# A change to a kernel

A Trainium2 kernel in raw Bass. Each change is traced through the code before it is run; then its result is given, and at the end why.

## The inputs

From the reference program:

~~~python
D_MODEL = 1024
BATCH = 1
SEQ = 512
DEPTH = 1
ATT_HEADS = 8
ATT_KV_HEADS = 2
ATT_GROUP = ATT_HEADS // ATT_KV_HEADS
HEAD_DIM = 64
WINDOW = 128
BLOCK = 128
ATT_Q = ATT_HEADS * HEAD_DIM
ATT_KV = ATT_KV_HEADS * HEAD_DIM
RWKV_HEADS = 8
RWKV_HEAD = 64
RWKV_DIM = RWKV_HEADS * RWKV_HEAD
DECAY_LORA = 64
ICLR_LORA = 64
GATE_LORA = 128
N_DIR = 2
GN_EPS = 64e-5
N_BRANCH = 2
N_EXPERTS = 16
EXPERT_FF = 2048
CAPACITY = 2
RMS_EPS = 1e-6
SHIFT_DIM = 3 * RWKV_DIM + N_DIR * DECAY_LORA + N_DIR * ICLR_LORA + GATE_LORA
GATE_DIM = N_BRANCH * D_MODEL
IN_DIM = ATT_Q + 2 * ATT_KV + SHIFT_DIM + GATE_DIM
IN_OFFSETS = (ATT_Q, ATT_Q + ATT_KV, ATT_Q + 2 * ATT_KV, ATT_Q + 2 * ATT_KV + SHIFT_DIM)
RWKV_OFFSETS = (RWKV_DIM, 2 * RWKV_DIM, 3 * RWKV_DIM,
                3 * RWKV_DIM + N_DIR * DECAY_LORA,
                3 * RWKV_DIM + N_DIR * (DECAY_LORA + ICLR_LORA))
kernel_name = "hybrid_swa_rwkv7_ecmoe_adaln"
F32 = jnp.float32
~~~

The reference program's inputs, by name, type and shape:

~~~text
x: float32 [1, 512, 1024]
c: float32 [1, 1024]
norm1_g: float32 [1, 1024]
norm2_g: float32 [1, 1024]
ada_w: float32 [1, 1024, 6144]
ada_b: float32 [1, 6144]
w_in: float32 [1, 1024, 4736]
attn_sink: float32 [1, 8]
shift_mu: float32 [1, 2, 1920]
decay_w0: float32 [1, 2, 512]
decay_w2: float32 [1, 2, 64, 512]
iclr_a0: float32 [1, 2, 512]
iclr_a2: float32 [1, 2, 64, 512]
gate_g2: float32 [1, 128, 512]
k_k: float32 [1, 512]
k_a: float32 [1, 512]
r_k: float32 [1, 8, 64]
lnx_g: float32 [1, 512]
lnx_b: float32 [1, 512]
w_br_attn: float32 [1, 512, 1024]
w_br_rwkv: float32 [1, 512, 1024]
w_out: float32 [1, 1024, 1024]
router_w: float32 [1, 1024, 16]
exp_w_gate: float32 [1, 16, 1024, 2048]
exp_w_up: float32 [1, 16, 1024, 2048]
exp_w_down: float32 [1, 16, 2048, 1024]
final_g: float32 [1024]
~~~

## The kernel

This version passes the check below. Parts that the changes do not touch are left out, as marked.

~~~python
from contextlib import ExitStack
import concourse.bass as bass
from concourse import mybir
P = 128
D, T = 1024, 512
KC = D // P
TT = T // P
HEADS, KV_HEADS, HD = 8, 2, 64
WINDOW = 128
RH, RN = 8, 64
CH = RH * RN
PAIRS = RH // 2
DIRS = 2
CHUNK = 64
STEPS = T // CHUNK
SUB = 16
LORA = 64
FEAT = 3 * CH + 2 * DIRS * LORA + 128
FB = FEAT // P
QB = HEADS * HD // P
RAWB = QB + 2 + FB
GATEB = 2 * D // P
GATE_COL = RAWB * P
NE, FF = 16, 2048
SLOTS = 2 * T // NE
EPAIRS = NE // 2
FBLK = FF // P
RING = 12
PER_PAIR = 2 * 24
GN_EPS, RMS_EPS = 64e-5, 1e-6
NEG = -1e30
KB = 256
ALU = mybir.AluOpType
ACT = mybir.ActivationFunctionType
AX = mybir.AxisListType
F32 = mybir.dt.float32
MU0, MU1, W0, A0, KKC, KAC, RKC, LG, LB, N1, CC = 0, 15, 30, 38, 46, 50, 54, 58, 62, 66, 74
NPAR = 82
class Signal:
    def __init__(self, sem):
        self.sem, self.n = sem, 0
    def step(self, eng, ins):
        self.n += 1
        ins.then_inc(self.sem, 1)
        eng.wait_ge(self.sem, self.n)
def hybrid_layer(nc, x, c, norm1_g, norm2_g, ada_w, ada_b, w_in, attn_sink, shift_mu, decay_w0,
# ... lines 47 to 49 left out
    with ctx:
        def sb(name, cols, rows=P):
            return ctx.enter_context(nc.sbuf_tensor(name, [rows, cols], F32))[:, :]
        sems = {}
        def sem(name):
            if name not in sems:
                sems[name] = ctx.enter_context(nc.semaphore(name))
            return sems[name]
        mod_rows = nc.dram_tensor("mod_rows", (32, P), F32, kind="Internal").ap()
        gate_pre = nc.dram_tensor("gate_pre", (GATEB * P, T), F32, kind="Internal").ap()
        rank_rows = nc.dram_tensor("rank_rows", (NE, T), F32, kind="Internal").ap()
        gate_rows = nc.dram_tensor("gate_rows", (NE, T), F32, kind="Internal").ap()
        arena = sb("arena", 196 * KB)
        def at(kb, cols):
            return arena[:, int(kb * KB):int(kb * KB) + cols]
        ident = sb("ident", P)
        head_ones = sb("head_ones", P)
# ... lines 67 to 78 left out
        pcol = sb("pcol", NPAR)
# ... lines 80 to 83 left out
        mu_rest = sb("mu_rest", FB)
        one_minus_ka = sb("one_minus_ka", PAIRS)
        sinks = sb("sinks", HEADS)
        stat = sb("stat", 48)
        att_stat = sb("att_stat", 6 * HEADS)
        Pc = sb("Pc", STEPS * DIRS * PAIRS)
        LW, A_, KD, LC, E_ = (at(o, 16 * KB) for o in (0, 16, 32, 48, 64))
        hT = at(80, 16 * KB)
        attT, GG, BON = at(96, 8 * KB), at(104, 8 * KB), at(112, 8 * KB)
        Vt, Rt, Kt, KKt = at(120, 8 * KB), at(128, 8 * KB), at(136, 8 * KB), at(144, 8 * KB)
        X0 = 152
        x_in = LW
        raw = at(80 - 2 * RAWB, RAWB * T)
        ada_ring = [at(120 + 8 * s, 8 * KB) for s in range(4)]
        ada_acc = at(X0, 24 * KB)
        w_grp = [at(16, 16 * KB), at(96, 16 * KB)]
        par_rows, adab_rows, mod_rows_sb = at(X0 + 24, P), at(X0 + 25, P), at(X0 + 26, P)
        wd_t, ad_t, gd_t = (at(X0 + 24 + 2 * n, T) for n in range(3))
        w2_sb, a2_sb, g2_sb = (at(X0 + 30 + 2 * n, T) for n in range(3))
        kpad = at(X0, 2 * T)
# ... lines 104 to 106 left out
        o_nat = at(X0 + 18, T)
        q_scaled = at(112, QB * T)
        w_gate_ring = [at(66, 8 * KB), at(172, 8 * KB), at(180, 8 * KB)]
        gate_stage = [at(74 + 2 * n, T) for n in range(3)]
        names = ["al_bd", "be_bd", "ka_bd", "v_bd", "be_nat", "ka_nat", "v_natp", "AkT", "Qs",
                 "D1", "D1T", "Fm", "Pt", "D2", "D2T"]
        place = {"al_bd": X0, "be_bd": X0 + 4, "ka_bd": X0 + 8, "v_bd": X0 + 12}
# ... lines 114 to 121 left out
        def four(ap):
            return ap.rearrange("p (d m t) -> p d m t", d=DIRS, m=PAIRS)
        def bd(ap):
            return ap.rearrange("p (d m t) -> p d m t", d=DIRS, m=PAIRS)
        def by(ap, n):
            return ap.rearrange("p (n t) -> p n t", n=n)
        gates = at(128, 32 * KB)
        wba, wbr = at(80, 16 * KB), at(64, 16 * KB)
        wo = at(0, 32 * KB)
        rwT = at(32, 8 * KB)
# ... lines 132 to 134 left out
        x2 = at(96, 16 * KB)
        h2 = at(112, 16 * KB)
        macc = at(128, 16 * KB)
        s2b, sh2b, gt1b, gt2b = (at(144 + 4 * n, D) for n in range(4))
        n2b = at(176, D)
        h2T = at(176, 16 * KB)
# ... lines 141 to 151 left out
        router_sb = at(140, KC * NE)
        top8 = sb("top8", 8, NE)
        rankT = sb("rankT", TT * NE)
        psum = ctx.enter_context(nc.psum_tensor("psum", [P, 8 * 512], F32))[:, :]
        def bank(b):
            return psum[:, b * 512:(b + 1) * 512]
        def gates_out(eng):
            for b in range(3):
                eng.wait_ge(sem(f"gate_out{b}"), 16 * len(range(b, GATEB, 3)))
        def mod_columns(pe, lo, hi):
            pe.wait_ge(sem("ada_used"), KC if hi <= 16 else 3 * KC)
            pe.wait_ge(sem("pcol_ready"), 2)
            for b in range(lo, hi):
                ins = nc.tensor.matmul(psum[:, 256 + b:257 + b], ada_acc[:, b * P:(b + 1) * P],
                                       ones_col[:, 0:1], start=True, stop=True)
            ins.then_inc(sem("mod_mm"), 1)
        def shifted(f):
            if f < 12:
                return by((Rt, Kt, Vt)[f // 4], 4)[:, f % 4, :]
            return (wd_t, ad_t, gd_t)[f - 12]
# ... lines 172 to 177 left out
        def scan_bank(name, d):
            return bank(2 * products[name] + d)
        def scan_made(eng, i, name, d):
            which, names = ("scan_copies", copies) if name in copies else ("scan_vecs", vecs)
            eng.wait_ge(sem(which), 2 * len(names) * i + 2 * names.index(name) + d + 1)
        def scan_product(eng, i, name, d):
            eng.wait_ge(sem("scan_mm"), 2 * len(p_names) * (i + 1) + 2 * p_names.index(name) + d + 1)
# ... lines 185 to 187 left out
        def _(sp):
# ... lines 189 to 203 left out
            def ada_piece(n):
                if n >= 4:
                    sp.wait_ge(sem("ada_used"), n - 3)
                load(ada_ring[n % 4], ada_w[0, (n % KC) * P:(n % KC + 1) * P,
                                            (n // KC) * 2048:(n // KC + 1) * 2048], f"ada_in{n % 4}")
# ... lines 209 to 228 left out
            sp.wait_ge(sem("shift_done"), FB)
# ... lines 230 to 239 left out
                sp.wait_ge(sem("gate_raw"), idx + 1)
                load(gate_pre[idx * P:(idx + 1) * P, :], gate_stage[idx % 3], f"gate_out{idx % 3}")
            sp.wait_ge(sem("gate_mm"), GATEB)
            load(by(wba, 4), w_br_attn[0].rearrange("(k p) n -> p k n", p=P), "wbr_in")
            gates_out(sp)
            sp.wait_ge(sem("scan_done"), 1)
            load(by(gates, GATEB), gate_pre.rearrange("(g p) t -> p g t", p=P), "gates_in")
# ... lines 247 to 249 left out
            def expert_chunk(i, j):
                kind, k, e = j // 16, (j % 16) // 2, j % 2
                if kind < 2:
                    w = exp_w_up if kind else exp_w_gate
                    src = w[0, bass.ds(2 * i + e, 1), k * P:(k + 1) * P, :].rearrange("o p n -> p (o n)")
                    load(ring[j % RING], src, f"ring{j % RING}_in")
                else:
                    src = exp_w_down[0, bass.ds(2 * i + e, 1), 2 * k * P:(2 * k + 2) * P, :] \
                        .rearrange("o (b p) n -> p (o b) n", p=P)
                    load(by(ring[j % RING], 2), src, f"ring{j % RING}_in")
# ... lines 260 to 262 left out
            sp.wait_ge(sem("mod_rows_out"), 16)
# ... lines 264 to 276 left out
            sp.wait_ge(sem("h2_ready"), TT)
# ... lines 278 to 283 left out
            def pair_rows(i):
                for e in range(2):
                    for dst, src in ((rank_b, rank_rows), (gate_b, gate_rows)):
                        load(dst[e * SLOTS:(e + 1) * SLOTS, :],
                             src[bass.ds(2 * i + e, 1), :].partition_broadcast(SLOTS), "pair_rows_in")
# ... lines 289 to 308 left out
        def _(pool):
            order = Signal(sem("pool_order"))
            s = lambda ins: order.step(pool, ins)
            def select(o, i, pattern, base, cm, fill, op=ALU.is_ge):
                s(nc.gpsimd.affine_select(out=o, in_=i, compare_op=op, fill=fill, base=base,
                                          pattern=pattern, channel_multiplier=cm))
# ... lines 315 to 355 left out
            for h in range(2):
                s(nc.gpsimd.iota(slot_col[h * 64:(h + 1) * 64, :], [[0, 1]], base=0, channel_multiplier=1,
                                 allow_small_or_imprecise_dtypes=True))
            pool.wait_ge(sem("dist_abs"), 1)
            select(neg_dist, neg_dist, [[1, 3 * P]], 0, -1, NEG)
            select(neg_dist, neg_dist, [[-1, 3 * P]], 2 * P, 1, NEG)
            pool.sem_inc(sem("consts_ready"), 1)
            pool.wait_ge(sem("prep_done"), 1)
            halves = half_sel.unsqueeze(1).unsqueeze(3).broadcast_to([P, PAIRS, 2, CHUNK])
            token = lambda i, d: bass.ds(pool.snap(i * CHUNK if d == 0 else (STEPS - 1) * CHUNK - i * CHUNK), CHUNK)
            ar = alrho.rearrange("p (d m w t) -> p d m w t", d=DIRS, m=PAIRS, w=2)
            with pool.Fori(0, STEPS) as i:
                toks = [token(i, d) for d in range(DIRS)]
                def spread(n, one, d):
                    return nc.gpsimd.tensor_tensor(
                        bd(tile[n])[:, d].rearrange("p m (h t) -> p m h t", h=2),
                        one.unsqueeze(2).broadcast_to([P, PAIRS, 2, CHUNK]), halves, ALU.mult)
# ... lines 373 to 386 left out
        def _(pe):
# ... lines 388 to 398 left out
                    pe.wait_ge(sem("proj_bank_free"), 1)
# ... lines 400 to 403 left out
            def project(dst_sem, grp, lhs, idx, mod8, free):
                pe.wait_ge(sem("proj_bank_free"), free)
                for k in range(KC):
                    ins = mm(bank(mod8), lhs(k), by(hT, KC)[:, k, :], start=(k == 0), stop=(k == KC - 1))
                ins.then_inc(sem(dst_sem), 1)
            def plain(g, j):
                return lambda k: by(w_grp[g], KC)[:, k, j * P:(j + 1) * P]
            pe.wait_ge(sem("proj_bank_free"), KC)
# ... lines 412 to 422 left out
            pe.wait_ge(sem("proj_bank_free"), KC + RAWB)
# ... lines 424 to 472 left out
                def transpose_probs(h):
                    n = q * HEADS + h
                    pe.wait_ge(sem("probs_ready"), n + 1)
                    if n >= 2:
                        pe.wait_ge(sem("pT_ready"), n - 1)
                    for j in range(hi - lo):
                        ins = nc.tensor.transpose(bank(4 + n % 2)[:, j * P:(j + 1) * P],
                                                  p_all.rearrange("p (h t) -> p h t", h=HEADS)[:, h, j * P:(j + 1) * P], ident)
                    ins.then_inc(sem("pT_mm"), 1)
# ... lines 482 to 502 left out
            pe.wait_ge(sem("attT_ready"), TT)
            pe.wait_ge(sem("kk_sq"), 1)
            for m in range(PAIRS):
                mm(bank(m), head_ones, by(E_[:, 0:8 * KB], PAIRS)[:, m, :], start=True, stop=True) \
                    .then_inc(sem("kk_mm"), 1)
            pe.wait_ge(sem("bonus_in"), 1)
            for m in range(PAIRS):
                mm(bank(4 + m), head_ones, by(E_[:, 8 * KB:16 * KB], PAIRS)[:, m, :], start=True, stop=True) \
                    .then_inc(sem("bonus_mm"), 1)
            B = {n: bd(t) for n, t in tile.items()}
            S_bd = bd(state)
            ar = alrho.rearrange("p (d m x) -> p d m x", d=DIRS, m=PAIRS)
            Q = tile["Qs"].rearrange("p (d w m t) -> p w d m t", w=2, d=DIRS, m=PAIRS)
            pe.sem_inc(sem("scan_mm"), 2 * len(p_names))
            with pe.Fori(0, STEPS) as i:
                def product(name, waits, terms, width=P, signal=True, first=True, last=True):
                    for d in range(DIRS):
                        for w in waits:
# ... lines 521 to 531 left out
                def transposed(name, waits, src):
                    for d in range(DIRS):
                        for w in waits:
                            scan_made(pe, i, w, d) if w != "state_ready" else pe.wait_ge(sem(w), 2 * i + d + 1)
                        for m in range(PAIRS):
                            ins = nc.tensor.transpose(scan_bank(name, d)[:, m * P:(m + 1) * P],
                                                      B[src][:, d, m, :], ident)
                        ins.then_inc(sem("scan_mm"), 1)
                def t_(n):
                    return lambda d, m: B[n][:, d, m, :]
# ... lines 542 to 574 left out
            for m in range(PAIRS):
                mm(bank(4 + m), head_ones, by(yT[:, 8 * KB:16 * KB], PAIRS)[:, m, :], start=True, stop=True) \
                    .then_inc(sem("gn_var_mm"), 1)
            pe.wait_ge(sem("wbr_in"), 32)
            pe.wait_ge(sem("rwT_ready"), 1)
            pe.wait_ge(sem("gn_centred"), 1)
            pe.wait_ge(sem("gn_vare"), PAIRS)
            for m in range(KC):
                if m >= 4:
                    pe.wait_ge(sem("mixT_ready"), m - 3)
                for n, (w, src) in enumerate(((wba, attT), (wbr, rwT))):
                    for k in range(4):
                        ins = mm(bank(2 * (m % 4) + n), by(w, 4)[:, k, m * P:(m + 1) * P],
                                 by(src, 4)[:, k, :], start=(k == 0), stop=(k == 3))
                ins.then_inc(sem("mix_mm"), 1)
            pe.wait_ge(sem("wo_in"), 16)
            pe.wait_ge(sem("mixT_ready"), KC)
            for t in range(TT):
                for n in range(2):
                    for k in range(KC):
                        ins = mm(bank(2 * t + n), by(mixT, KC)[:, k, t * P:(t + 1) * P],
                                 by(wo, KC)[:, k, n * 512:(n + 1) * 512], start=(k == 0), stop=(k == KC - 1))
                ins.then_inc(sem("out_mm"), 1)
            pe.wait_ge(sem("h2_ready"), TT)
            for k in range(KC):
                if k >= 4:
                    pe.wait_ge(sem("h2T_ready"), k - 3)
                for t in range(TT):
                    ins = nc.tensor.transpose(bank(k % 4)[:, t * P:(t + 1) * P],
                                              by(h2, TT)[:, t, k * P:(k + 1) * P], ident)
                ins.then_inc(sem("h2T_mm"), 1)
            pe.wait_ge(sem("h2T_ready"), KC)
            pe.wait_ge(sem("rows_in"), 80)
            for t in range(TT):
                for k in range(KC):
                    ins = mm(bank(4 + t)[:, 0:NE], by(h2T, KC)[:, k, t * P:(t + 1) * P],
                             by(router_sb, KC)[:, k, :], start=(k == 0), stop=(k == KC - 1))
            ins.then_inc(sem("router_mm"), 1)
            pe.wait_ge(sem("aff_ready"), 1)
            for t in range(TT):
                ins = nc.tensor.transpose(bank(0)[0:NE, t * P:(t + 1) * P], by(aff, TT)[:, t, :], ident)
# ... lines 616 to 666 left out
        def _(act):
# ... lines 668 to 683 left out
            for idx in range(4):
                act.wait_ge(sem("proj_mm"), idx + 1)
                fn(rawb[:, idx, :], bank(idx), ACT.Copy).then_inc(sem("proj_bank_free"), 1)
            with act.Fori(0, 2) as it:
                for j in range(8):
                    act.wait_ge(sem("proj_mm"), 8 * it + 4 + j + 1)
                    fn(raw[:, bass.ds(8 * T * it + (4 + j) * T, T)], bank((4 + j) % 8), ACT.Copy) \
                        .then_inc(sem("proj_bank_free"), 1)
            act.wait_ge(sem("proj_mm"), 21)
            fn(rawb[:, 20, :], bank(4), ACT.Copy).then_inc(sem("proj_bank_free"), 1)
            act.wait_ge(sem("ada_used"), 3 * KC)
            act.wait_ge(sem("mu_ready"), 1)
            act.wait_ge(sem("mod_rows_out"), 16)
            act.wait_ge(sem("proj_bank_free"), KC + RAWB)
            for f in range(FB):
                fn(shifted(f), rawb[:, QB + 2 + f, :], ACT.Copy, scale=mu_rest[:, f:f + 1]) \
                    .then_inc(sem("shift_0"), 1)
            act.wait_ge(sem("shift_done"), FB)
            fn(wd_t, wd_t, ACT.Tanh).then_inc(sem("lora_x"), 1)
            fn(gd_t, gd_t, ACT.Sigmoid).then_inc(sem("lora_x"), 1)
# ... lines 704 to 719 left out
            def gate_out(idx):
                act.wait_ge(sem("gate_mm"), idx + 1)
                if idx >= 3:
                    act.wait_ge(sem(f"gate_out{idx % 3}"), 16 * (idx // 3))
                fn(gate_stage[idx % 3], bank(2 + idx % 2), ACT.Copy).then_inc(sem("gate_raw"), 1)
            act.wait_ge(sem("lora_mm"), 20)
            for q in range(TT):
# ... lines 727 to 737 left out
                fn(by(attT, 4)[:, :, q * P:(q + 1) * P], by(bank(7), 4), ACT.Copy) \
                    .then_inc(sem("attT_ready"), 1)
            act.wait_ge(sem("kk_raw"), 1)
            gates_out(act)
            fn(E_[:, 0:8 * KB], KKt, ACT.Square).then_inc(sem("kk_sq"), 1)
            for m in range(PAIRS):
                act.wait_ge(sem("kk_mm"), m + 1)
                fn(by(E_[:, 0:8 * KB], PAIRS)[:, m, :], bank(m), ACT.Sqrt).then_inc(sem("kk_norm"), 1)
            act.wait_ge(sem("bonus_mm"), 4)
            act.wait_ge(sem("kk_done"), 1)
            fn(E_, LC, ACT.Exp).then_inc(sem("exp_lc"), 1)
            fn(LW, LW, ACT.Exp).then_inc(sem("exp_lcw"), 1)
            act.wait_ge(sem("exp_lc"), 1)
            fn(LC, LC, ACT.Exp, scale=-1.0).then_inc(sem("exp_neg"), 1)
            act.sem_inc(sem("y_free"), 2)
            yv = four(yT)
            B = {n: bd(t) for n, t in tile.items()}
            with act.Fori(0, STEPS) as i:
                def copy_out(name, dst):
                    for d in range(DIRS):
                        scan_product(act, i, name, d)
                        fn(B[dst][:, d], by(scan_bank(name, d), PAIRS), ACT.Copy).then_inc(sem("scan_copies"), 1)
# ... lines 760 to 770 left out
                for d in range(DIRS):
                    tok = bass.ds(i * CHUNK if d == 0 else (STEPS - 1) * CHUNK - i * CHUNK, CHUNK)
                    scan_product(act, i, "Y", d)
                    fn(yv[:, d, :, tok], by(scan_bank("Y", d)[:, 0:PAIRS * CHUNK], PAIRS), ACT.Copy) \
                        .then_inc(sem("y_free"), 1)
            act.wait_ge(sem("gn_centred"), 1)
            fn(yT[:, 8 * KB:16 * KB], yT[:, 0:8 * KB], ACT.Square).then_inc(sem("gn_sq"), 1)
            act.wait_ge(sem("gn_vare"), 4)
            fn(gn_tmp, gn_tmp, ACT.Sqrt).then_inc(sem("gn_std"), 1)
            act.wait_ge(sem("gates_in"), 16)
            for n in range(4):
                g = gates[:, n * 2048:(n + 1) * 2048]
                fn(g, g, ACT.Sigmoid).then_inc(sem("gate_ready"), 1)
            for t in range(TT):
                act.wait_ge(sem("x2_ready"), t + 1)
                fn(at(180, D), by(x2, TT)[:, t, :], ACT.Square, accum_out=stat[:, 8 + t:9 + t]) \
                    .then_inc(sem("x2_sq"), 1)
                act.wait_ge(sem("x2_sq"), t + 1)
            act.wait_ge(sem("x2_ms"), 1)
            fn(stat[:, 16:20], stat[:, 12:16], ACT.Sqrt).then_inc(sem("x2_rms"), 1)
            act.wait_ge(sem("h2_ready"), TT)
            for k in range(KC):
                act.wait_ge(sem("h2T_mm"), k + 1)
                fn(by(h2T, KC)[:, k, :], bank(k % 4), ACT.Copy).then_inc(sem("h2T_ready"), 1)
            act.wait_ge(sem("lg_ready"), 1)
            fn(affs, affs, ACT.Exp).then_inc(sem("aff_exp"), 1)
            act.wait_ge(sem("affT_mm"), 1)
            fn(affT, bank(0)[0:NE, :], ACT.Copy).then_inc(sem("affT_ready"), 1)
            with act.Fori(0, EPAIRS) as i:
                for g in range(2):
                    act.wait_ge(sem("xe_mm"), 2 * i + g + 1)
                    fn(xeT[:, g * 512:(g + 1) * 512], bank(g), ACT.Copy).then_inc(sem("xe_ready"), 1)
                act.wait_ge(sem("ring_used"), PER_PAIR * i + 16)
                for n in range(4):
# ... lines 805 to 818 left out
        def _(dve):
# ... lines 820 to 822 left out
            dve.wait_ge(sem("params_T"), 2)
            v.tensor_copy(pcol, psum[:, 0:NPAR]).then_inc(sem("pcol_ready"), 1)
            v.tensor_copy(adab, psum[:, 128:176]).then_inc(sem("pcol_ready"), 1)
            dve.wait_ge(sem("pcol_ready"), 2)
            s(v.tensor_tensor(mu_rest, pcol[:, MU0:MU0 + FB], pcol[:, MU1:MU1 + FB], ALU.add))
            v.tensor_scalar(mu_rest, mu_rest, -1.0, 1.0, ALU.mult, ALU.add).then_inc(sem("mu_ready"), 1)
            s(v.tensor_scalar(one_minus_ka, pcol[:, KAC:KAC + 4], -1.0, 1.0, ALU.mult, ALU.add))
            dve.wait_ge(sem("sig_c"), 1)
            s(v.tensor_tensor(cond, pcol[:, CC:CC + KC], stat[:, 0:KC], ALU.mult))
# ... lines 832 to 835 left out
            def ada(n):
                dve.wait_ge(sem(f"ada_in{n % 4}"), 16 * (n // 4 + 1))
                k, part = n % KC, ada_acc[:, (n // KC) * 2048:(n // KC + 1) * 2048]
                if k == 0:
                    ins = v.tensor_scalar(part, ada_ring[n % 4], cond[:, 0:1], None, ALU.mult)
                else:
                    dve.wait_ge(sem("ada_used"), n)
                    ins = v.scalar_tensor_tensor(part, ada_ring[n % 4], cond[:, k:k + 1], part, ALU.mult, ALU.add)
                ins.then_inc(sem("ada_used"), 1)
            def rstd(src, ms_sem, rms_sem, base):
                v.tensor_scalar(stat[:, base + 4:base + 8], stat[:, base:base + 4], 1.0 / D, RMS_EPS,
                                ALU.mult, ALU.add).then_inc(sem(ms_sem), 1)
                dve.wait_ge(sem(rms_sem), 1)
                return v.reciprocal(stat[:, base + 12:base + 16], stat[:, base + 8:base + 12])
# ... lines 850 to 860 left out
            for k in range(KC):
                dve.wait_ge(sem("xT"), k + 1)
                v.tensor_scalar(by(hT, KC)[:, k, :], bank(k % 7 + 1), s1[:, k:k + 1], modT[:, k:k + 1],
                                ALU.mult, ALU.add).then_inc(sem("proj_bank_free"), 1)
            for n in range(KC, 3 * KC):
                ada(n)
            dve.sem_inc(sem("w2_free"), 1)
            dve.wait_ge(sem("mod_mm"), 2)
            v.tensor_tensor(modT[:, 16:48], psum[:, 272:304], adab[:, 16:48], ALU.add) \
                .then_inc(sem("modT_ready"), 1)
            dve.wait_ge(sem("modR"), 1)
            v.tensor_copy(mod_rows_sb[0:32, :], bank(1)[0:32, 0:P]).then_inc(sem("mod_rows_ready"), 1)
            rawb = by(raw, RAWB)
            for f in [12, 13, 14] + list(range(12)):
                dve.wait_ge(sem("shift_0"), FB)
                p = rawb[:, QB + 2 + f, :]
                o = shifted(f)
                s(v.scalar_tensor_tensor(o[:, 1:T], p[:, 0:T - 1], pcol[:, MU0 + f:MU0 + f + 1], o[:, 1:T],
                                         ALU.mult, ALU.add))
                v.scalar_tensor_tensor(o[:, 0:T - 1], p[:, 1:T], pcol[:, MU1 + f:MU1 + f + 1], o[:, 0:T - 1],
                                       ALU.mult, ALU.add).then_inc(sem("shift_done"), 1)
            dve.wait_ge(sem("mod_mm"), 2)
            q_all = raw[:, 0:QB * T]
            v.tensor_scalar(q_scaled, q_all, HD ** -0.5, None, ALU.mult).then_inc(sem("kpad_ready"), 1)
            dve.wait_ge(sem("consts_ready"), 1)
            for h in range(2):
# ... lines 887 to 947 left out
                    .then_inc(sem("o_ready"), 1)
            dve.wait_ge(sem("attT_mm"), TT)
            dve.sem_inc(sem("kk_raw"), 1)
            gates_out(dve)
            bon = E_[:, 8 * KB:16 * KB]
            s(v.tensor_tensor(bon, KD[:, 0:2048], KD[:, 2048:4096], ALU.add))
            for m in range(PAIRS):
                s(v.scalar_tensor_tensor(by(bon, 4)[:, m, :], by(Rt, 4)[:, m, :], pcol[:, RKC + m:RKC + m + 1],
                                         by(bon, 4)[:, m, :], ALU.mult, ALU.mult))
            dve.sem_inc(sem("bonus_in"), 1)
            dve.wait_ge(sem("kk_norm"), 4)
            nrm = E_[:, 0:8 * KB]
            s(v.tensor_scalar(nrm, nrm, 1e-12, None, ALU.max))
            s(v.reciprocal(nrm, nrm))
            s(v.tensor_tensor(KKt, KKt, nrm, ALU.mult))
            for m in range(PAIRS):
                dve.wait_ge(sem("bonus_mm"), m + 1)
                s(v.tensor_tensor(by(BON, 4)[:, m, :], bank(4 + m), by(Vt, 4)[:, m, :], ALU.mult))
            dve.sem_inc(sem("kk_done"), 1)
            for d in range(DIRS):
                h = slice(d * 2048, (d + 1) * 2048)
                s(v.tensor_tensor(A_[:, h], A_[:, h], KKt, ALU.mult))
            dve.wait_ge(sem("exp_lc"), 1)
            pcv = Pc.rearrange("p (s d m) -> p d m s", s=STEPS, d=DIRS)
            e5 = E_.rearrange("p (d m s t) -> p d m s t", d=DIRS, m=PAIRS, s=STEPS)
            s(v.tensor_copy(pcv[:, 0], e5[:, 0, :, :, CHUNK - 1]))
            for st in range(STEPS):
                s(v.tensor_copy(pcv[:, 1, :, st], e5[:, 1, :, STEPS - 1 - st, 0]))
            for d in range(DIRS):
                h = slice(d * 2048, (d + 1) * 2048)
                s(v.tensor_tensor(E_[:, h], E_[:, h], Rt, ALU.mult))
            dve.wait_ge(sem("exp_lcw"), 1)
            for d in range(DIRS):
                h = slice(d * 2048, (d + 1) * 2048)
                s(v.scalar_tensor_tensor(LW[:, h], LW[:, h], -1.0, KKt, ALU.mult, ALU.mult))
            dve.wait_ge(sem("exp_neg"), 1)
            s(v.tensor_tensor(A_, A_, LC, ALU.mult))
            s(v.tensor_tensor(KD, KD, LC, ALU.mult))
            dve.sem_inc(sem("prep_done"), 1)
            B = {n: bd(t) for n, t in tile.items()}
            S_bd = bd(state)
            s(v.memset(state, 0.0))
            dve.sem_inc(sem("state_ready"), 2)
            Q = tile["Qs"].rearrange("p (d w m t) -> p w d m t", w=2, d=DIRS, m=PAIRS)
            with dve.Fori(0, STEPS) as i:
                def masked(name, dst, mask):
                    for d in range(DIRS):
                        scan_product(dve, i, name, d)
                        v.tensor_tensor(B[dst][:, d], by(scan_bank(name, d), PAIRS),
                                        mask[:, d * P:(d + 1) * P].unsqueeze(1).broadcast_to([P, PAIRS, P]),
                                        ALU.mult).then_inc(sem("scan_vecs"), 1)
                def masked_halves(name, dst, mask):
                    for d in range(DIRS):
                        scan_product(dve, i, name, d)
                        v.tensor_tensor(B[dst][:, d].rearrange("p m (h t) -> p m h t", h=2),
                                        by(scan_bank(name, d), PAIRS)[:, :, 0:CHUNK].unsqueeze(2)
                                        .broadcast_to([P, PAIRS, 2, CHUNK]),
                                        by(mask[:, d * P:(d + 1) * P], 2).unsqueeze(1)
                                        .broadcast_to([P, PAIRS, 2, CHUNK]),
                                        ALU.mult).then_inc(sem("scan_vecs"), 1)
                def masked_rho(name, w):
                    for d in range(DIRS):
                        scan_product(dve, i, name, d)
                        v.tensor_tensor(Q[:, w, d], by(scan_bank(name, d), PAIRS)[:, :, CHUNK:2 * CHUNK],
                                        mask_QT[:, d * 64:(d + 1) * 64].unsqueeze(1)
                                        .broadcast_to([P, PAIRS, CHUNK]),
                                        ALU.mult).then_inc(sem("scan_vecs"), 1)
                def plus(name, dst, add):
                    for d in range(DIRS):
                        scan_product(dve, i, name, d)
                        v.tensor_tensor(B[dst][:, d], by(scan_bank(name, d), PAIRS), B[add][:, d], ALU.add) \
                            .then_inc(sem("scan_vecs"), 1)
# ... lines 1020 to 1056 left out
            dve.sem_inc(sem("gn_centred"), 1)
# ... lines 1058 to 1060 left out
                    .then_inc(sem("gn_vare"), 1)
# ... lines 1062 to 1068 left out
            s(v.tensor_tensor(rwT, rwT, BON, ALU.add))
            v.tensor_tensor(rwT, rwT, GG, ALU.mult).then_inc(sem("rwT_ready"), 1)
            tmp = [at(40, T), at(42, T)]
            gv = by(gates, GATEB)
            dve.wait_ge(sem("gate_ready"), 4)
            for m in range(KC):
                dve.wait_ge(sem("mix_mm"), m + 1)
                if m:
                    dve.wait_ge(sem("mixT_ready"), m)
                s(v.tensor_tensor(tmp[0], gv[:, m, :], bank(2 * (m % 4)), ALU.mult))
                s(v.tensor_tensor(tmp[1], gv[:, KC + m, :], bank(2 * (m % 4) + 1), ALU.mult))
                v.tensor_tensor(by(mixT, KC)[:, m, :], tmp[0], tmp[1], ALU.add).then_inc(sem("mixT_ready"), 1)
            dve.wait_ge(sem("rows_in"), 80)
            t1 = at(128, D)
            for t in range(TT):
                dve.wait_ge(sem("out_mm"), t + 1)
                if t:
                    dve.wait_ge(sem("x2_ready"), t)
                s(v.tensor_tensor(t1, psum[:, 1024 * t:1024 * t + 1024], gt1b, ALU.mult))
                v.tensor_tensor(by(x2, TT)[:, t, :], by(x2, TT)[:, t, :], t1, ALU.add) \
                    .then_inc(sem("x2_ready"), 1)
            dve.wait_ge(sem("n2_in"), 16)
            s(v.scalar_tensor_tensor(s2b, s2b, 1.0, n2b, ALU.add, ALU.mult))
            dve.wait_ge(sem("x2_sq"), TT)
            s(rstd(None, "x2_ms", "x2_rms", 8))
            for t in range(TT):
                s(v.scalar_tensor_tensor(by(h2, TT)[:, t, :], by(x2, TT)[:, t, :], stat[:, 20 + t:21 + t], s2b,
                                         ALU.mult, ALU.mult))
                v.tensor_tensor(by(h2, TT)[:, t, :], by(h2, TT)[:, t, :], sh2b, ALU.add) \
                    .then_inc(sem("h2_ready"), 1)
            dve.wait_ge(sem("router_mm"), 1)
            lg = psum[:, 2048:4096].rearrange("p (t n) -> p t n", t=TT)[:, :, 0:NE]
            mx = stat[:, 40:44]
            s(v.tensor_reduce(mx, lg, AX.X, ALU.max))
            v.tensor_tensor(by(affs, TT), lg, mx.unsqueeze(2).broadcast_to([P, TT, NE]), ALU.subtract) \
# ... lines 1104 to 1161 left out
_INS = ["x", "c", "norm1_g", "norm2_g", "ada_w", "ada_b", "w_in", "attn_sink", "shift_mu", "decay_w0",
        "decay_w2", "iclr_a0", "iclr_a2", "gate_g2", "k_k", "k_a", "r_k", "lnx_g", "lnx_b", "w_br_attn",
        "w_br_rwkv", "w_out", "router_w", "exp_w_gate", "exp_w_up", "exp_w_down", "final_g"]
def kernel(**inputs):
# ... lines 1166 to 1171 left out
    for name in _INS:
        a = _np.ascontiguousarray(inputs[name])
        arrays[f"in_{name}_dram"] = a
        args.append(nc.dram_tensor(f"in_{name}_dram", a.shape, _mybir.dt.from_np(a.dtype), kind="ExternalInput").ap())
    args.append(nc.dram_tensor("out_dram", (1, T, D), F32, kind="ExternalOutput").ap())
# ... lines 1177 to 1180 left out
~~~

## The check

Each version is built for the chip and then run in the instruction-level simulator with its race detector on. The run must end, and the outputs must be finite and agree with the reference within bounds. A version can fail by a data race, a semaphore race, a deadlock, NaN or inf, wrong values, a read of memory that it has not written, or a refusal by the build. The simulator fills memory that was never written with NaN and refuses most reads of bytes that still belong to an earlier tile. The race detector takes semaphore waits and drains, with what follows from them, as order. Queue order serves between TensorE's matmuls and transposes, except in the row-tile case below; on another engine it does not order a compute instruction's write after an earlier compute instruction's read, whatever the distance. It also counts as data races, when nothing orders them, two engines on one PSUM bank and 32-partition quadrant, reads included; two matmuls from different row tiles of one tiling mode into one bank and quadrant; and two Pool instructions in which different Q7 cores both read or both write the same 16 partitions, the cores being counted from each operand's start partition. A wait on an engine's compute instruction covers its earlier compute instructions. Most reads of SBUF or PSUM bytes last written under another tensor's name are refused, padding included.

## Change 1, to the kernel above

~~~diff
--- before.py
+++ after.py
@@ -97,7 +97,7 @@
         ada_ring = [at(120 + 8 * s, 8 * KB) for s in range(4)]
         ada_acc = at(X0, 24 * KB)
         w_grp = [at(16, 16 * KB), at(96, 16 * KB)]
-        par_rows, adab_rows, mod_rows_sb = at(X0 + 24, P), at(X0 + 25, P), at(X0 + 26, P)
+        par_rows, adab_rows, mod_rows_sb = at(X0 + 24, P), at(X0 + 25, P), at(X0 + 39, P)
         wd_t, ad_t, gd_t = (at(X0 + 24 + 2 * n, T) for n in range(3))
         w2_sb, a2_sb, g2_sb = (at(X0 + 30 + 2 * n, T) for n in range(3))
         kpad = at(X0, 2 * T)
@@ -107,6 +107,7 @@
         o_nat = at(X0 + 18, T)
         q_scaled = at(112, QB * T)
         w_gate_ring = [at(66, 8 * KB), at(172, 8 * KB), at(180, 8 * KB)]
+        head_rk = at(X0 + 18, PAIRS * P)
         gate_stage = [at(74 + 2 * n, T) for n in range(3)]
         names = ["al_bd", "be_bd", "ka_bd", "v_bd", "be_nat", "ka_nat", "v_natp", "AkT", "Qs",
                  "D1", "D1T", "Fm", "Pt", "D2", "D2T"]
@@ -360,6 +361,18 @@
             select(neg_dist, neg_dist, [[1, 3 * P]], 0, -1, NEG)
             select(neg_dist, neg_dist, [[-1, 3 * P]], 2 * P, 1, NEG)
             pool.sem_inc(sem("consts_ready"), 1)
+            pool.wait_ge(sem("kk_raw"), 1)
+            bon = at(X0 + 8, 8 * KB)
+            s(nc.gpsimd.tensor_tensor(bon, KD[:, 0:2048], KD[:, 2048:4096], ALU.add))
+            s(nc.gpsimd.tensor_tensor(bon, bon, Rt, ALU.mult))
+            pool.sem_inc(sem("bonus_in"), 1)
+            pool.wait_ge(sem("exp_lc"), 1)
+            pool.wait_ge(sem("Pc_ready"), 1)
+            for d in range(DIRS):
+                h = slice(d * 2048, (d + 1) * 2048)
+                s(nc.gpsimd.tensor_tensor(E_[:, h], E_[:, h], Rt, ALU.mult))
+            pool.wait_ge(sem("exp_neg"), 1)
+            s(nc.gpsimd.tensor_tensor(KD, KD, LC, ALU.mult))
             pool.wait_ge(sem("prep_done"), 1)
             halves = half_sel.unsqueeze(1).unsqueeze(3).broadcast_to([P, PAIRS, 2, CHUNK])
             token = lambda i, d: bass.ds(pool.snap(i * CHUNK if d == 0 else (STEPS - 1) * CHUNK - i * CHUNK), CHUNK)
@@ -503,11 +516,11 @@
             pe.wait_ge(sem("attT_ready"), TT)
             pe.wait_ge(sem("kk_sq"), 1)
             for m in range(PAIRS):
-                mm(bank(m), head_ones, by(E_[:, 0:8 * KB], PAIRS)[:, m, :], start=True, stop=True) \
+                mm(bank(m), head_ones, by(at(X0, 8 * KB), PAIRS)[:, m, :], start=True, stop=True) \
                     .then_inc(sem("kk_mm"), 1)
-            pe.wait_ge(sem("bonus_in"), 1)
+            pe.wait_ge(sem("bonus_in"), 2)
             for m in range(PAIRS):
-                mm(bank(4 + m), head_ones, by(E_[:, 8 * KB:16 * KB], PAIRS)[:, m, :], start=True, stop=True) \
+                mm(bank(4 + m), head_rk[:, m * P:(m + 1) * P], by(at(X0 + 8, 8 * KB), PAIRS)[:, m, :], start=True, stop=True) \
                     .then_inc(sem("bonus_mm"), 1)
             B = {n: bd(t) for n, t in tile.items()}
             S_bd = bd(state)
@@ -575,41 +588,56 @@
             for m in range(PAIRS):
                 mm(bank(4 + m), head_ones, by(yT[:, 8 * KB:16 * KB], PAIRS)[:, m, :], start=True, stop=True) \
                     .then_inc(sem("gn_var_mm"), 1)
+            def branch(w, src, b, m):
+                for k in range(4):
+                    ins = mm(bank(b), by(w, 4)[:, k, m * P:(m + 1) * P], by(src, 4)[:, k, :],
+                             start=(k == 0), stop=(k == 3))
+                return ins
+            pe.wait_ge(sem("gn_centred"), 1)
+            pe.wait_ge(sem("wbr_in"), 16)
+            for m in range(4):
+                branch(wba, attT, m, m)
             pe.wait_ge(sem("wbr_in"), 32)
+            pe.wait_ge(sem("gn_vare"), PAIRS)
             pe.wait_ge(sem("rwT_ready"), 1)
-            pe.wait_ge(sem("gn_centred"), 1)
-            pe.wait_ge(sem("gn_vare"), PAIRS)
             for m in range(KC):
                 if m >= 4:
                     pe.wait_ge(sem("mixT_ready"), m - 3)
-                for n, (w, src) in enumerate(((wba, attT), (wbr, rwT))):
-                    for k in range(4):
-                        ins = mm(bank(2 * (m % 4) + n), by(w, 4)[:, k, m * P:(m + 1) * P],
-                                 by(src, 4)[:, k, :], start=(k == 0), stop=(k == 3))
-                ins.then_inc(sem("mix_mm"), 1)
+                    branch(wba, attT, m % 4, m)
+                branch(wbr, rwT, 4 + m % 4, m).then_inc(sem("mix_mm"), 1)
             pe.wait_ge(sem("wo_in"), 16)
             pe.wait_ge(sem("mixT_ready"), KC)
-            for t in range(TT):
+            def out_proj(t):
                 for n in range(2):
                     for k in range(KC):
                         ins = mm(bank(2 * t + n), by(mixT, KC)[:, k, t * P:(t + 1) * P],
                                  by(wo, KC)[:, k, n * 512:(n + 1) * 512], start=(k == 0), stop=(k == KC - 1))
                 ins.then_inc(sem("out_mm"), 1)
-            pe.wait_ge(sem("h2_ready"), TT)
-            for k in range(KC):
-                if k >= 4:
-                    pe.wait_ge(sem("h2T_ready"), k - 3)
-                for t in range(TT):
-                    ins = nc.tensor.transpose(bank(k % 4)[:, t * P:(t + 1) * P],
+            def h2_transposed(t):
+                pe.wait_ge(sem("h2_ready"), t + 1)
+                for k in range(KC):
+                    ins = nc.tensor.transpose(bank(2 * t + k // 4)[:, (k % 4) * P:(k % 4 + 1) * P],
                                               by(h2, TT)[:, t, k * P:(k + 1) * P], ident)
                 ins.then_inc(sem("h2T_mm"), 1)
-            pe.wait_ge(sem("h2T_ready"), KC)
+            def router(t):
+                pe.wait_ge(sem("h2T_ready"), t + 1)
+                for k in range(KC):
+                    ins = mm(bank(2 * t)[:, 0:NE], by(h2T, KC)[:, k, t * P:(t + 1) * P],
+                             by(router_sb, KC)[:, k, :], start=(k == 0), stop=(k == KC - 1))
+                ins.then_inc(sem("router_mm"), 1)
+            out_proj(0)
+            out_proj(1)
             pe.wait_ge(sem("rows_in"), 80)
-            for t in range(TT):
-                for k in range(KC):
-                    ins = mm(bank(4 + t)[:, 0:NE], by(h2T, KC)[:, k, t * P:(t + 1) * P],
-                             by(router_sb, KC)[:, k, :], start=(k == 0), stop=(k == KC - 1))
-            ins.then_inc(sem("router_mm"), 1)
+            h2_transposed(0)
+            out_proj(2)
+            router(0)
+            h2_transposed(1)
+            out_proj(3)
+            router(1)
+            h2_transposed(2)
+            router(2)
+            h2_transposed(3)
+            router(3)
             pe.wait_ge(sem("aff_ready"), 1)
             for t in range(TT):
                 ins = nc.tensor.transpose(bank(0)[0:NE, t * P:(t + 1) * P], by(aff, TT)[:, t, :], ident)
@@ -691,13 +719,6 @@
                         .then_inc(sem("proj_bank_free"), 1)
             act.wait_ge(sem("proj_mm"), 21)
             fn(rawb[:, 20, :], bank(4), ACT.Copy).then_inc(sem("proj_bank_free"), 1)
-            act.wait_ge(sem("ada_used"), 3 * KC)
-            act.wait_ge(sem("mu_ready"), 1)
-            act.wait_ge(sem("mod_rows_out"), 16)
-            act.wait_ge(sem("proj_bank_free"), KC + RAWB)
-            for f in range(FB):
-                fn(shifted(f), rawb[:, QB + 2 + f, :], ACT.Copy, scale=mu_rest[:, f:f + 1]) \
-                    .then_inc(sem("shift_0"), 1)
             act.wait_ge(sem("shift_done"), FB)
             fn(wd_t, wd_t, ACT.Tanh).then_inc(sem("lora_x"), 1)
             fn(gd_t, gd_t, ACT.Sigmoid).then_inc(sem("lora_x"), 1)
@@ -738,13 +759,11 @@
                 fn(by(attT, 4)[:, :, q * P:(q + 1) * P], by(bank(7), 4), ACT.Copy) \
                     .then_inc(sem("attT_ready"), 1)
             act.wait_ge(sem("kk_raw"), 1)
-            gates_out(act)
-            fn(E_[:, 0:8 * KB], KKt, ACT.Square).then_inc(sem("kk_sq"), 1)
+            fn(at(X0, 8 * KB), KKt, ACT.Square).then_inc(sem("kk_sq"), 1)
             for m in range(PAIRS):
                 act.wait_ge(sem("kk_mm"), m + 1)
-                fn(by(E_[:, 0:8 * KB], PAIRS)[:, m, :], bank(m), ACT.Sqrt).then_inc(sem("kk_norm"), 1)
-            act.wait_ge(sem("bonus_mm"), 4)
-            act.wait_ge(sem("kk_done"), 1)
+                fn(by(at(X0, 8 * KB), PAIRS)[:, m, :], bank(m), ACT.Sqrt).then_inc(sem("kk_norm"), 1)
+            gates_out(act)
             fn(E_, LC, ACT.Exp).then_inc(sem("exp_lc"), 1)
             fn(LW, LW, ACT.Exp).then_inc(sem("exp_lcw"), 1)
             act.wait_ge(sem("exp_lc"), 1)
@@ -781,17 +800,21 @@
             for n in range(4):
                 g = gates[:, n * 2048:(n + 1) * 2048]
                 fn(g, g, ACT.Sigmoid).then_inc(sem("gate_ready"), 1)
+            def h2_out(t):
+                act.wait_ge(sem("h2T_mm"), t + 1)
+                fn(by(h2T, KC)[:, :, t * P:(t + 1) * P], by(psum[:, 1024 * t:1024 * (t + 1)], KC), ACT.Copy) \
+                    .then_inc(sem("h2T_ready"), 1)
             for t in range(TT):
                 act.wait_ge(sem("x2_ready"), t + 1)
-                fn(at(180, D), by(x2, TT)[:, t, :], ACT.Square, accum_out=stat[:, 8 + t:9 + t]) \
+                if t:
+                    act.wait_ge(sem("x2_sq"), t)
+                fn(at(132, D), by(x2, TT)[:, t, :], ACT.Square, accum_out=stat[:, 8 + t:9 + t]) \
                     .then_inc(sem("x2_sq"), 1)
-                act.wait_ge(sem("x2_sq"), t + 1)
-            act.wait_ge(sem("x2_ms"), 1)
-            fn(stat[:, 16:20], stat[:, 12:16], ACT.Sqrt).then_inc(sem("x2_rms"), 1)
-            act.wait_ge(sem("h2_ready"), TT)
-            for k in range(KC):
-                act.wait_ge(sem("h2T_mm"), k + 1)
-                fn(by(h2T, KC)[:, k, :], bank(k % 4), ACT.Copy).then_inc(sem("h2T_ready"), 1)
+                act.wait_ge(sem("x2_ms"), t + 1)
+                fn(stat[:, 16 + t:17 + t], stat[:, 12 + t:13 + t], ACT.Sqrt).then_inc(sem("x2_rms"), 1)
+                if t:
+                    h2_out(t - 1)
+            h2_out(TT - 1)
             act.wait_ge(sem("lg_ready"), 1)
             fn(affs, affs, ACT.Exp).then_inc(sem("aff_exp"), 1)
             act.wait_ge(sem("affT_mm"), 1)
@@ -825,7 +848,7 @@
             v.tensor_copy(adab, psum[:, 128:176]).then_inc(sem("pcol_ready"), 1)
             dve.wait_ge(sem("pcol_ready"), 2)
             s(v.tensor_tensor(mu_rest, pcol[:, MU0:MU0 + FB], pcol[:, MU1:MU1 + FB], ALU.add))
-            v.tensor_scalar(mu_rest, mu_rest, -1.0, 1.0, ALU.mult, ALU.add).then_inc(sem("mu_ready"), 1)
+            s(v.tensor_scalar(mu_rest, mu_rest, -1.0, 1.0, ALU.mult, ALU.add))
             s(v.tensor_scalar(one_minus_ka, pcol[:, KAC:KAC + 4], -1.0, 1.0, ALU.mult, ALU.add))
             dve.wait_ge(sem("sig_c"), 1)
             s(v.tensor_tensor(cond, pcol[:, CC:CC + KC], stat[:, 0:KC], ALU.mult))
@@ -865,20 +888,22 @@
             for n in range(KC, 3 * KC):
                 ada(n)
             dve.sem_inc(sem("w2_free"), 1)
+            dve.wait_ge(sem("ada_used"), 3 * KC)
+            rawb = by(raw, RAWB)
+            for f in range(FB):
+                dve.wait_ge(sem("proj_bank_free"), KC + QB + 2 + f + 1)
+                p = rawb[:, QB + 2 + f, :]
+                o = shifted(f)
+                s(v.tensor_scalar(o, p, mu_rest[:, f:f + 1], None, ALU.mult))
+                s(v.scalar_tensor_tensor(o[:, 1:T], p[:, 0:T - 1], pcol[:, MU0 + f:MU0 + f + 1], o[:, 1:T],
+                                         ALU.mult, ALU.add))
+                v.scalar_tensor_tensor(o[:, 0:T - 1], p[:, 1:T], pcol[:, MU1 + f:MU1 + f + 1], o[:, 0:T - 1],
+                                       ALU.mult, ALU.add).then_inc(sem("shift_done"), 1)
             dve.wait_ge(sem("mod_mm"), 2)
             v.tensor_tensor(modT[:, 16:48], psum[:, 272:304], adab[:, 16:48], ALU.add) \
                 .then_inc(sem("modT_ready"), 1)
             dve.wait_ge(sem("modR"), 1)
             v.tensor_copy(mod_rows_sb[0:32, :], bank(1)[0:32, 0:P]).then_inc(sem("mod_rows_ready"), 1)
-            rawb = by(raw, RAWB)
-            for f in [12, 13, 14] + list(range(12)):
-                dve.wait_ge(sem("shift_0"), FB)
-                p = rawb[:, QB + 2 + f, :]
-                o = shifted(f)
-                s(v.scalar_tensor_tensor(o[:, 1:T], p[:, 0:T - 1], pcol[:, MU0 + f:MU0 + f + 1], o[:, 1:T],
-                                         ALU.mult, ALU.add))
-                v.scalar_tensor_tensor(o[:, 0:T - 1], p[:, 1:T], pcol[:, MU1 + f:MU1 + f + 1], o[:, 0:T - 1],
-                                       ALU.mult, ALU.add).then_inc(sem("shift_done"), 1)
             dve.wait_ge(sem("mod_mm"), 2)
             q_all = raw[:, 0:QB * T]
             v.tensor_scalar(q_scaled, q_all, HD ** -0.5, None, ALU.mult).then_inc(sem("kpad_ready"), 1)
@@ -948,44 +973,38 @@
                     .then_inc(sem("o_ready"), 1)
             dve.wait_ge(sem("attT_mm"), TT)
             dve.sem_inc(sem("kk_raw"), 1)
-            gates_out(dve)
-            bon = E_[:, 8 * KB:16 * KB]
-            s(v.tensor_tensor(bon, KD[:, 0:2048], KD[:, 2048:4096], ALU.add))
             for m in range(PAIRS):
-                s(v.scalar_tensor_tensor(by(bon, 4)[:, m, :], by(Rt, 4)[:, m, :], pcol[:, RKC + m:RKC + m + 1],
-                                         by(bon, 4)[:, m, :], ALU.mult, ALU.mult))
+                s(v.tensor_scalar(head_rk[:, m * P:(m + 1) * P], head_ones, pcol[:, RKC + m:RKC + m + 1], None,
+                                  ALU.mult))
             dve.sem_inc(sem("bonus_in"), 1)
             dve.wait_ge(sem("kk_norm"), 4)
-            nrm = E_[:, 0:8 * KB]
+            nrm = at(X0, 8 * KB)
             s(v.tensor_scalar(nrm, nrm, 1e-12, None, ALU.max))
             s(v.reciprocal(nrm, nrm))
             s(v.tensor_tensor(KKt, KKt, nrm, ALU.mult))
-            for m in range(PAIRS):
-                dve.wait_ge(sem("bonus_mm"), m + 1)
-                s(v.tensor_tensor(by(BON, 4)[:, m, :], bank(4 + m), by(Vt, 4)[:, m, :], ALU.mult))
-            dve.sem_inc(sem("kk_done"), 1)
-            for d in range(DIRS):
-                h = slice(d * 2048, (d + 1) * 2048)
-                s(v.tensor_tensor(A_[:, h], A_[:, h], KKt, ALU.mult))
             dve.wait_ge(sem("exp_lc"), 1)
             pcv = Pc.rearrange("p (s d m) -> p d m s", s=STEPS, d=DIRS)
             e5 = E_.rearrange("p (d m s t) -> p d m s t", d=DIRS, m=PAIRS, s=STEPS)
             s(v.tensor_copy(pcv[:, 0], e5[:, 0, :, :, CHUNK - 1]))
             for st in range(STEPS):
                 s(v.tensor_copy(pcv[:, 1, :, st], e5[:, 1, :, STEPS - 1 - st, 0]))
+            dve.sem_inc(sem("Pc_ready"), 1)
             for d in range(DIRS):
                 h = slice(d * 2048, (d + 1) * 2048)
-                s(v.tensor_tensor(E_[:, h], E_[:, h], Rt, ALU.mult))
+                s(v.tensor_tensor(A_[:, h], A_[:, h], KKt, ALU.mult))
             dve.wait_ge(sem("exp_lcw"), 1)
             for d in range(DIRS):
                 h = slice(d * 2048, (d + 1) * 2048)
                 s(v.scalar_tensor_tensor(LW[:, h], LW[:, h], -1.0, KKt, ALU.mult, ALU.mult))
             dve.wait_ge(sem("exp_neg"), 1)
             s(v.tensor_tensor(A_, A_, LC, ALU.mult))
-            s(v.tensor_tensor(KD, KD, LC, ALU.mult))
+            for m in range(PAIRS):
+                dve.wait_ge(sem("bonus_mm"), m + 1)
+                s(v.tensor_tensor(by(BON, 4)[:, m, :], bank(4 + m), by(Vt, 4)[:, m, :], ALU.mult))
             dve.sem_inc(sem("prep_done"), 1)
             B = {n: bd(t) for n, t in tile.items()}
             S_bd = bd(state)
+            dve.wait_ge(sem("mod_rows_out"), 16)
             s(v.memset(state, 0.0))
             dve.sem_inc(sem("state_ready"), 2)
             Q = tile["Qs"].rearrange("p (d w m t) -> p w d m t", w=2, d=DIRS, m=PAIRS)
@@ -1075,11 +1094,13 @@
                 dve.wait_ge(sem("mix_mm"), m + 1)
                 if m:
                     dve.wait_ge(sem("mixT_ready"), m)
-                s(v.tensor_tensor(tmp[0], gv[:, m, :], bank(2 * (m % 4)), ALU.mult))
-                s(v.tensor_tensor(tmp[1], gv[:, KC + m, :], bank(2 * (m % 4) + 1), ALU.mult))
+                s(v.tensor_tensor(tmp[0], gv[:, m, :], bank(m % 4), ALU.mult))
+                s(v.tensor_tensor(tmp[1], gv[:, KC + m, :], bank(4 + m % 4), ALU.mult))
                 v.tensor_tensor(by(mixT, KC)[:, m, :], tmp[0], tmp[1], ALU.add).then_inc(sem("mixT_ready"), 1)
             dve.wait_ge(sem("rows_in"), 80)
             t1 = at(128, D)
+            dve.wait_ge(sem("n2_in"), 16)
+            s(v.scalar_tensor_tensor(s2b, s2b, 1.0, n2b, ALU.add, ALU.mult))
             for t in range(TT):
                 dve.wait_ge(sem("out_mm"), t + 1)
                 if t:
@@ -1087,17 +1108,17 @@
                 s(v.tensor_tensor(t1, psum[:, 1024 * t:1024 * t + 1024], gt1b, ALU.mult))
                 v.tensor_tensor(by(x2, TT)[:, t, :], by(x2, TT)[:, t, :], t1, ALU.add) \
                     .then_inc(sem("x2_ready"), 1)
-            dve.wait_ge(sem("n2_in"), 16)
-            s(v.scalar_tensor_tensor(s2b, s2b, 1.0, n2b, ALU.add, ALU.mult))
-            dve.wait_ge(sem("x2_sq"), TT)
-            s(rstd(None, "x2_ms", "x2_rms", 8))
-            for t in range(TT):
+                dve.wait_ge(sem("x2_sq"), t + 1)
+                v.tensor_scalar(stat[:, 12 + t:13 + t], stat[:, 8 + t:9 + t], 1.0 / D, RMS_EPS,
+                                ALU.mult, ALU.add).then_inc(sem("x2_ms"), 1)
+                dve.wait_ge(sem("x2_rms"), t + 1)
+                s(v.reciprocal(stat[:, 20 + t:21 + t], stat[:, 16 + t:17 + t]))
                 s(v.scalar_tensor_tensor(by(h2, TT)[:, t, :], by(x2, TT)[:, t, :], stat[:, 20 + t:21 + t], s2b,
                                          ALU.mult, ALU.mult))
                 v.tensor_tensor(by(h2, TT)[:, t, :], by(h2, TT)[:, t, :], sh2b, ALU.add) \
                     .then_inc(sem("h2_ready"), 1)
-            dve.wait_ge(sem("router_mm"), 1)
-            lg = psum[:, 2048:4096].rearrange("p (t n) -> p t n", t=TT)[:, :, 0:NE]
+            dve.wait_ge(sem("router_mm"), TT)
+            lg = psum.rearrange("p (t n) -> p t n", t=TT)[:, :, 0:NE]
             mx = stat[:, 40:44]
             s(v.tensor_reduce(mx, lg, AX.X, ALU.max))
             v.tensor_tensor(by(affs, TT), lg, mx.unsqueeze(2).broadcast_to([P, TT, NE]), ALU.subtract) \
~~~

### Trace

1. Hunks in order.
 - `mod_rows_sb` moves from KB 178 to KB 191; `head_rk` is new at KB 170..172.
 - Pool gets the bonus product (KB 160..168), `E_ *= Rt` and `KD *= LC`, using `kk_raw`, `bonus_in`, `exp_lc`, `Pc_ready`, `exp_neg`.
 - PE: the norm matmuls read KB 152..160 and the bonus matmuls use `head_rk`.
 - PE: the mix stage is split, attention into banks 0..3 and RWKV into 4..7, with a new wait `wbr_in` 16.
 - PE: out projection, transposes and router are interleaved per token tile.
 - ACT: first shift pass removed, `gates_out` moved, per-tile rms and `h2_out`.
 - DVE: whole shift moved before `mod_mm` 2, bonus work reduced, per-tile norm, `lg` at stride 1024.

2. Shift counts. DVE waits `proj_bank_free` at `KC + QB + 2 + f + 1`. f=0 gives 8+7=15, so raw blocks 0..6 are copied and block 6 is needed. f=7 gives 22, block 13. f=14 gives 29=8+21, block 20. DVE's own eight increments precede all of ACT's, since PE waits for `KC` before projecting. Outputs in `Rt`, `Kt`, `Vt` (KB 120..144) overlie `ada_ring`, read only by `ada`; `dve.wait_ge(sem("ada_used"), 3 * KC)` closes that. Each in-place step is separated by `s(...)`.

3. What did the old order give? `shift_done` used to imply `mod_mm` 2; now it does not. Does SP then load over `ada_acc` (152..176) while `mod_columns` reads it? `w_gate_ring[1]` (172..180) touches it, but also covers `wd_t`/`ad_t`, so its load must follow the lora matmuls. In the old order `shift_done` came after `mod_mm` 2 and lora after `shift_done`, so on PE the mod matmuls precede lora. That suspicion closes by order on the PE queue, assuming the hidden SP wait is on lora. Bank 1 is read by the DVE copy into `mod_rows_sb`, which no longer precedes `lora_x`. Whether lora writes bank 1 without `mod_rows_ready` stands in left-out lines; not guessed.

4. `mod_rows_sb` at 191..191.5: the printed attention buffers stay below 172, gate weights end at 188, lora weights at 188. `dve.wait_ge(sem("mod_rows_out"), 16)` now precedes the memset of `state`. The placement of `state` is left out.

5. Pool bonus. `kk_raw` comes after DVE saw `attT_mm` TT, which PE raised after `o_ready`; that covers the earlier DVE writes of `KD` and `Rt`, and the PE reads of attention buffers at 152..172. `head_rk` overlies `o_nat`, whose transposes are what `attT_mm` reports. The two `bonus_in` increments sum to the 2 that PE waits for, each after a completed `s(...)`. Scaling row k of `head_ones` by the column `RKC + m` and contracting over k equals the old product. All Pool operands are SBUF, legal.

6. `E_` (64..80) overlies `w_gate_ring[0]` and `gate_stage`. Its first writer is now ACT's `fn(E_, LC, ACT.Exp)`, right after `gates_out(act)`. DVE reads `E_` for `Pc` and then raises `Pc_ready`; Pool waits for it before multiplying. `KD *= LC` and `A_ *= LC` only share a read. Pool's loop follows its own waits. DVE raises `prep_done` after `bonus_mm` 4, so `ka_bd` over KB 160 cannot overtake the bonus matmuls. No fault in what is printed.

7. PSUM there: banks 2 and 3 were last read by ACT's gate copies, which precede the Square carrying `kk_sq`; PE waits for it. `BON` reads of banks 4..7 finish before `prep_done`.

8. Mix stage, semaphore side. PE now does:
 `pe.wait_ge(sem("wbr_in"), 16)` then `branch(wba, attT, m, m)`, and later `pe.wait_ge(sem("wbr_in"), 32)`.
 SP issues `load(by(wba, 4), w_br_attn..., "wbr_in")` after `gate_mm`, then `gates_out(sp)`, `scan_done`, the gates load, and in left-out lines the other 16, which must be `wbr`. Can both be in flight? The printed waits between the two loads are on gate stores and on the scan; none is on `wbr_in`, and nothing in the scan reads `wba`. So no printed line orders the completion of the first DMA before the issue of the second.

9. What can meet 16? The total is 32 from two DMAs. The Trainium skill, page "DMA: Bandwidth & Descriptors", says that each DMA's engines finish independently, that two DMAs in flight sharing one semaphore can pass a partial threshold before the first has landed, and that queue order gives no completion order. So 8+8 meets 16, or all 16 from `wbr`, with `wba` incomplete. The old code waited only for 32, the full total, which has no such ambiguity.

10. Could another PE wait rescue it? Before it stands `gn_centred`, which depends on the scan and on group-norm matmuls, none of which reads `wba` or waits for `wbr_in`. Timing makes `wba` almost surely landed, yet time is not order. The values would be right, and the detector has a wait that different increments can meet. A hidden SP wait for `wbr_in` 16 would remove it, and the old code, whose PE waits for 32, had no need of one.

11. Mix banks: attention m=0..3 into banks 0..3 after `gn_centred`; RWKV into 4..7 after `gn_vare` 4. For m=4 PE waits `mixT_ready` 1, for m=7 it waits 4; DVE has then read the two banks. DVE indices `m % 4` and `4 + m % 4` match.

12. Tail, for deadlock. PE out(0), out(1), then `h2_ready` 1, which needs `x2_sq` 1 and `x2_rms` 1 from ACT's trip 0. Router(0) needs `h2T_ready` 1, given in ACT's trip 1, which needs `out_mm` 2: issued. Router(1) needs `out_mm` 3: issued. Router(3) needs `h2_out(3)` after the loop. No cycle. Banks 2t and 2t+1 pass from DVE (`h2_ready`) to PE to ACT (`h2T_ready`) to PE. `lg` takes 16 columns at 1024t, matching `bank(2 * t)`.

13. Tail buffers: `n2b` (176..180) is consumed before the loop, ahead of `h2T`; ACT's scratch moved from 180 to 132..136, beside `t1` at 128..132. `h2` (112..128) is now written while PE reads `mixT`, whose place is left out. Other hidden waiters on `h2T_ready`, whose maximum fell from 8 to 4, are not visible.

14. Weighing. The shared `wbr_in` threshold is the one fault the printed lines establish, and it needs no particular timing for a detector that works by order. The bank 1 copy, `mixT` and `n2_in` depend on unseen lines. The forecast is a semaphore race at PE's wait for `wbr_in` 16; a pass would require an unseen wait between the two loads.

Verdict before the run: it fails with a semaphore race (chance of passing: 27 in 100).

### Result

The version failed with a semaphore race.

~~~text
SemaphoreRace: PE (I-2117) waits for semaphore $125 wbr_in >= 16, which can be met by SP (I-199) (incremented it to 16) and also by SP (I-205) (incremented it to 32): on hardware the wait may pass after either.
~~~

## Trying a fix

Steps 8 to 10 found this. `wbr_in` is $125; I-2117 is PE's new wait for 16; I-199 is SP's `wba` load, and I-205, after the gates load, likely the left-out `wbr` load. The second load must be issued after the first has completed.

~~~diff
--- before.py
+++ after.py
@@ -245,4 +245,5 @@
             gates_out(sp)
             sp.wait_ge(sem("scan_done"), 1)
+            sp.wait_ge(sem("wbr_in"), 16)
             load(by(gates, GATEB), gate_pre.rearrange("(g p) t -> p g t", p=P), "gates_in")
             load(by(wbr, 4), w_br_rwkv[0].rearrange("(k p) n -> p k n", p=P), "wbr_in")
~~~

SP now issues the second `wbr_in` load after the first one's 16 increments, so 16 can mean only `wba`, and the total stays 32 for every waiter. The `wba` load is issued before the new wait and depends on nothing after it, so no deadlock arises. What remains is a data race the first message hid: the bank 1 copy, `mixT` against `h2`, or `n2b` against left-out loads. A pass is the likelier end. Chance of passing: 77 in 100.

The patched version passed the check.

The pass confirms that SP's wait before the gates load orders the two `wbr_in` increments; the version was not run on a chip. The patch cures the fault. It gives up the overlap of an unfinished `wba` load with the gates load and the later load. "The second load must be issued after the first has completed" is too strong: a separate semaphore for `wba` would also do. The kernel listing leaves the second load out; the patch's context line shows it right after the gates load.

## Why change 1 failed

A wait for part of a semaphore's total is sound if the increment it does not count is ordered after the wait, or after the increments it counts. Here neither held: the message says that the wait may pass after either load, and the DMA page of the Trainium skill says why two DMAs in flight on one semaphore can do this. Before the change, PE waited only for the sum of both loads.

A chip would read incomplete `wba` only if that load were still in flight when the second started, after the whole scan: unlikely, but ordered by nothing.

The trace in hindsight. Steps 8 to 10 decided it, and they hold but for one case in step 9, "all 16 from `wbr`, with `wba` incomplete". Both loads have 128 partitions, so each uses all 16 DMA engines. By the Trainium skill, page "DMA: Bandwidth & Descriptors", an engine's increment lands only after every earlier write from that engine, so 16 increments from `wbr` would mean that `wba` had landed. The mixed count, such as 8 + 8, is the real hazard. The recounts of step 2 hold too: waits of 15, 22 and 29 for f = 0, 7 and 14. Step 8 inferred the second load from left-out lines, and the message confirms it with the increment to 32. Step 10 named the wait on SP that would remove the race, and the patch supplies it. Steps 3, 4 and 13 rested on left-out lines for bank 1, `state` and `mixT`, and step 7 on unseen users of the banks. The patched version keeps all of those places unchanged, so the check finds no fault in them.

To carry over. When a change adds a wait for a partial count on a semaphore that several DMAs raise, check that the later DMA is issued only after that wait has passed, or after a wait for the earlier DMA's full count. If neither holds, wait for the combined total or give each DMA its own semaphore.
